# A change to a kernel

A Trainium2 kernel in raw Bass. Each change is traced through the code before it is run; then its result is given, and at the end why.

## The inputs

From the reference program:

~~~python
D_MODEL = 1024
BATCH = 1
SEQ = 512
DEPTH = 2
DEC_BATCH = 8
DEC_SEQ = 1
PAST_LEN = 4096
PAGE_SIZE = 128
N_EVEN = (DEPTH + 1) // 2
N_ODD = DEPTH // 2
EPS = 1e-6
A_HEADS = 4
A_WIDTH = D_MODEL // 2
A_DK = A_WIDTH // A_HEADS
A_DV = A_DK
A_CONV = 4
A_CHUNK = 64
B_HEAD = 64
B_WIDTH = D_MODEL // 2
B_HEADS = B_WIDTH // B_HEAD
B_LORA_W = 64
B_LORA_A = 64
B_LORA_G = 128
B_SHIFT_WIDTH = 3 * B_WIDTH + B_LORA_W + B_LORA_A + B_LORA_G
B_LN_EPS = 64e-5
EVEN_PROJ = 4 * A_WIDTH + 2 * A_HEADS + B_SHIFT_WIDTH
C_DK = 128
C_DV = 128
C_HEADS = D_MODEL // C_DK
C_WIDTH = C_HEADS * C_DK
C_CHUNK = 32
P_HEADS = 8
P_NKEYS = 128
P_NEXPERTS = P_NKEYS * P_NKEYS
P_DKEY = 256
P_TOPK = 16
P_BLOCK = 64
kernel_name = 'hybrid_mlstm_rwkv7_hgrn2_peer_step'
~~~

The reference program's inputs, by name, type and shape:

~~~text
x_prompt: float32 [1, 512, 1024]
x_sample: float32 [8, 1, 1024]
c_prompt: float32 [1, 1024]
c_sample: float32 [8, 1024]
state_mlstm_C: float32 [1, 8, 4, 128, 128]
state_mlstm_n: float32 [1, 8, 4, 128]
state_mlstm_m: float32 [1, 8, 4]
state_mlstm_conv: float32 [1, 8, 3, 1024]
state_rwkv_S: float32 [1, 8, 8, 64, 64]
state_rwkv_shift: float32 [1, 8, 1, 1792]
state_hgrn_S: float32 [1, 8, 8, 128, 128]
norm_mix_g: float32 [2, 1024]
norm_ffn_g: float32 [2, 1024]
norm_final_g: float32 [1024]
ada_w: float32 [2, 1024, 6144]
ada_b: float32 [2, 6144]
even_w_in: float32 [1, 1024, 3848]
even_w_out: float32 [1, 1024, 1024]
mlstm_conv_w: float32 [1, 4, 1024]
mlstm_conv_b: float32 [1, 1024]
mlstm_gate_b: float32 [1, 8]
mlstm_norm_g: float32 [1, 512]
rwkv_mu: float32 [1, 1792]
rwkv_w0: float32 [1, 512]
rwkv_w2: float32 [1, 64, 512]
rwkv_a0: float32 [1, 512]
rwkv_a2: float32 [1, 64, 512]
rwkv_g2: float32 [1, 128, 512]
rwkv_k_k: float32 [1, 512]
rwkv_k_a: float32 [1, 512]
rwkv_r_k: float32 [1, 512]
rwkv_ln_g: float32 [1, 512]
rwkv_ln_b: float32 [1, 512]
odd_w_in: float32 [1, 1024, 4096]
odd_w_out: float32 [1, 1024, 1024]
hgrn_lb_logits: float32 [1, 1024]
hgrn_norm_g: float32 [1, 128]
peer_w_q: float32 [2, 1024, 2048]
peer_keys: float32 [2, 8, 2, 128, 128]
peer_u: float32 [2, 16384, 1024]
peer_v: float32 [2, 16384, 1024]
~~~

## The kernel

This version passes the check below. Parts that the changes do not touch are left out, as marked.

~~~python
from contextlib import ExitStack
import numpy as np
import concourse.bass as bass
from concourse import mybir
from concourse.alu_op_type import AluOpType as ALU
ACT = mybir.ActivationFunctionType
AX = mybir.AxisListType.X
F32 = mybir.dt.float32
F32R = mybir.dt.float32r
U32 = mybir.dt.uint32
P = 128
D = 1024
DT = D // P
T = 512
TT = T // P
B = 8
# ... lines 17 to 26 left out
NK, NH, TOPK = 128, 8, 16
RING = 3
MU = 256
class Signal:
    def __init__(self, s, name):
        self.sem = s.ctx.enter_context(s.nc.semaphore(name))
        self.base = 0
    def at(self, n):
        return self.base + n
    def close(self, n):
        self.base += n
class Chain(Signal):
    def link(self, eng, ins):
        self.base += 1
        ins.then_inc(self.sem, 1)
        eng.wait_ge(self.sem, self.base)
# ... lines 43 to 50 left out
        for i, (at, size) in enumerate(self.free):
# ... lines 52 to 63 left out
        for at, n in self.free:
# ... lines 65 to 88 left out
    place = []
    count = {"act": 0, "dve": 0}
    for _, _, who, _ in groups:
# ... lines 92 to 94 left out
    through = [max([i + 1 for i, g in enumerate(groups) if g[0] == b]) for b in range(len(blocks))]
# ... lines 96 to 148 left out
def copy(eng, nc, out, in_):
    return nc.scalar.copy(out, in_) if eng is nc.scalar else nc.vector.tensor_copy(out, in_)
def feature_tile(s, b, c0, m, src, engine, drain, kt=DT):
# ... lines 152 to 159 left out
def token_tile(s, b, tile, src, c0, width, engine, drain, kt=DT):
# ... lines 161 to 174 left out
        for src, at in pieces:
# ... lines 176 to 181 left out
ROWS = {}
# ... lines 183 to 192 left out
        at = 0
# ... lines 194 to 201 left out
    rows, xtok = s.rows, s.xtok
    def put(name, src, at=0):
        tile, first, _ = ROWS[name]
# ... lines 205 to 220 left out
    first = [(xtok[:, i, :], io["x_prompt"][0, i * P:(i + 1) * P, :]) for i in range(TT)]
# ... lines 222 to 233 left out
        def keep(out, pattern, base, mult, op, in_=o, fill=0.0):
            pool_ins = nc.gpsimd.affine_select(out=out, in_=in_, pattern=pattern, base=base,
                                               channel_multiplier=mult, compare_op=op, fill=fill)
            s.pool_chain.link(pool, pool_ins)
# ... lines 238 to 244 left out
        for dst, src in first:
            sp.dma_start(dst, src).then_inc(s.x_loaded.sem, 16)
        sp.wait_ge(s.consts.sem, s.consts.at(1))
        for dst, src in early:
# ... lines 249 to 259 left out
    begin.dve, begin.pool, begin.sp, begin.act, begin.pe = dve_first, masks, load_x, load_rest, x_there
# ... lines 261 to 281 left out
    tile, first, _ = ROWS[name]
# ... lines 283 to 287 left out
        self.s, self.layer, self.first, self.count = s, layer, first, last - first
        self.ring, self.rows, self.slots = ring, rows, ring.shape[1]
# ... lines 290 to 308 left out
    def keep(self, act, i):
        s = self.s
        act.wait_ge(s.mod_made.sem, s.mod_made.at(i + 1))
        if i >= 2:
            act.wait_ge(s.mod_turned.sem, s.mod_turned.at(i - 1))
        s.nc.scalar.copy(self.rows[:, i % 2, :], s.ps[0:NB, self.made[i], 0:MU]).then_inc(s.mod_kept.sem, 1)
# ... lines 315 to 345 left out
    def close(self):
        s = self.s
        for sem in (s.mod_made, s.mod_kept, s.mod_turned, s.mod_done):
            sem.close(self.count)
        for slot in range(self.slots):
            s.mod_loaded[slot].close(16 * len(range(slot, self.count, self.slots)))
def mix_norm(s, layer, blocks, mods=None):
    nc = s.nc
    ps, x, h = s.ps, s.x, s.h
# ... lines 355 to 420 left out
    for sem, n in ((s.sq_ready, DT), (s.sq_paired, DT // 2), (s.sum_ready, 1), (s.root_ready, 2), (s.xn_ready, DT), (s.gain_ready, 1)):
# ... lines 422 to 464 left out
    begin.sp = begin.act = begin.pe = lambda engine: None
# ... lines 466 to 580 left out
    ps, rw = s.ps, e.rw
    heads = lambda ap: ap.rearrange("p (h t) -> p h t", h=AH)
    at = lambda h: slice(h * P, (h + 1) * P)
# ... lines 584 to 741 left out
    for sem in (s.ml_rows, s.ml_counted):
        sem.close(1)
    s.ml_asked.close(TT - 1)
    for sem in (s.ml_sums, s.ml_masked, s.ml_scored, s.ml_exped, s.ml_keyed, s.ml_outer, s.ml_carried, s.ml_read,
                s.ml_inverse, s.ml_spread, s.ml_kept, s.ml_done):
# ... lines 747 to 749 left out
    ps = s.ps
# ... lines 751 to 825 left out
def head_norm(s, buf, heads, gains, gate, sq, pick, blocks=()):
    nc = s.nc
    ps = s.ps
# ... lines 829 to 891 left out
def residual_projection(s, weight, part, kt=DT):
# ... lines 893 to 911 left out
    link = lambda ins: s.pool_chain.link(pool, ins)
# ... lines 913 to 915 left out
        link(nc.gpsimd.affine_select(out=o, in_=ones, pattern=[[-n, P // n], [0, n]], base=0,
                                     channel_multiplier=1, compare_op=ALU.is_ge, fill=0.0))
        ins = nc.gpsimd.affine_select(out=o, in_=o, pattern=[[n, P // n], [0, n]], base=n - 1,
                                      channel_multiplier=-1, compare_op=ALU.is_ge, fill=0.0)
# ... lines 920 to 922 left out
    link = lambda ins: s.dve_chain.link(dve, ins)
# ... lines 924 to 951 left out
    ps = s.ps
# ... lines 953 to 960 left out
        for i, (_, _, n, dst) in enumerate(e.stores):
# ... lines 962 to 979 left out
    begin.sp, begin.act, begin.pe, begin.dve, begin.pool = loads, curves, lora_there, squares, cleared
# ... lines 981 to 1071 left out
def rwkv_samples(s, e):
    nc = s.nc
    ps, xb = s.ps, e.xb
# ... lines 1075 to 1079 left out
    with nc.Block() as block:
# ... lines 1081 to 1122 left out
        def _(dve):
# ... lines 1124 to 1129 left out
            for b in range(B):
                S = e.S[:, b]
                row = [row_of(b, i).rearrange("p (a k) -> p a k", a=4) for i in range(5)]
# ... lines 1133 to 1198 left out
def rwkv_chunks(s, e):
    nc = s.nc
    ps, xb = s.ps, e.xb
    chunk_rows = (slice(0, 64), slice(64, P))
    heads = [(i % 2, 64 * (i // 2)) for i in range(4)]
    def place(x, blk):
# ... lines 1205 to 1213 left out
    def products(pe, x):
        mm, b = nc.tensor.matmul, 4 * x
# ... lines 1216 to 1218 left out
        for blk in range(TT):
# ... lines 1220 to 1222 left out
            def both(bank, lhs, rhs):
# ... lines 1224 to 1331 left out
    def sums(dve, x):
# ... lines 1333 to 1341 left out
        for blk in range(TT):
# ... lines 1343 to 1345 left out
            done = lambda ins: ins.then_inc(did.sem, 1)
# ... lines 1347 to 1408 left out
    def copies(act, x):
# ... lines 1410 to 1412 left out
        for blk in range(TT):
            tl, t, chunks = place(x, blk)
            pe_of = lambda n: act.wait_ge(made.sem, made.at(CHAIN_PE * blk + n))
            done = lambda ins: ins.then_inc(did.sem, 1)
# ... lines 1417 to 1451 left out
    def alternate(stream, engine):
        first, second = stream(engine, 0), stream(engine, 1)
# ... lines 1454 to 1472 left out
    ps, xb = s.ps, e.xb
# ... lines 1474 to 1522 left out
    ps = s.ps
# ... lines 1524 to 1611 left out
    e.S, e.rows, e.sprod, e.sa = e.take([P, B, 4, 64], [P, 5, 512], [P, 4, 64], [P, 4])
# ... lines 1613 to 1635 left out
HC = 2 * NH
HK = NH * TOPK
GT = 16
GJ = 8
TJ = 2
NG = NK // GJ
# ... lines 1642 to 1648 stand in the diff
    if n % TJ == 0:
        dve.wait_ge(q.u_loaded[slot].sem, q.u_loaded[slot].at(128 * (pair // 2 + 1)))
# ... lines 1651 to 1671 left out
def peer_start(s, q, layer):
    nc = s.nc
    ps, x, h = s.ps, s.x, s.h
# ... lines 1675 to 1679 left out
    with nc.Block() as block:
        @block.sync
        def _(sp):
# ... lines 1683 to 1698 left out
            sp.wait_ge(q.hrow_kept.sem, q.hrow_kept.at(1))
            sp.dma_start(s.hrow_dram, q.hrow.rearrange("b k p -> b (k p)")).then_inc(q.hrow_stored.sem, 16)
            for k in range(HC):
                if k % 2 == 1 and WQ + k // 2 < HC // 2:
                    load_w(WQ + k // 2)
# ... lines 1704 to 1716 stand in the diff
            mm = nc.tensor.matmul
            def scores(k):
                pe.wait_ge(q.q_act.sem, q.q_act.at(k + 1))
                pe.wait_ge(q.q_dve.sem, q.q_dve.at(k + 1))
# ... lines 1721 to 1728 stand in the diff
                ins.then_inc(q.sc_made.sem, 1)
                group = k // 4
                if k % 4 == 0 and group >= 2:
                    pe.wait_ge(q.ss_kept.sem, q.ss_kept.at(group - 1))
                if k == 0:
                    pe.wait_ge(q.hrow_kept.sem, q.hrow_kept.at(1))
# ... lines 1735 to 1775 left out
        def _(act):
# ... lines 1777 to 1780 left out
            for j, part in enumerate((left, right)):
                act.wait_ge(s.sum_ready.sem, s.sum_ready.at(1 + j))
                a.activation(s.rstd[:, part], ps[:, j, 0:widths[j]], ACT.Sqrt, bias=s.small[:, 0:1],
                             scale=1.0 / D).then_inc(s.root_ready.sem, 1)
            for j in range(2):
                for k in range(DT):
                    act.wait_ge(q.xn.sem, q.xn.at(2 * j + k // 4 + 1))
# ... lines 1788 to 1800 stand in the diff
                    if group >= 2:
                        act.wait_ge(q.ss_stored[group % 2].sem, q.ss_stored[group % 2].at(16))
                    a.copy(q.ssc[:, group % 2], ps[0:B, 6 + group % 2, :]).then_inc(q.ss_kept.sem, 1)
            for k in range(HC):
                act.wait_ge(q.asked.sem, q.asked.at(k + 1))
                a.copy(q.qT[:, k % 2, left], ps[:, bank(k), 0:widths[0]]).then_inc(q.q_act.sem, 1)
# ... lines 1807 to 1817 left out
        def _(dve):
# ... lines 1819 to 1826 left out
            for j, part in enumerate((left, right)):
# ... lines 1828 to 1830 left out
                for k in (0, 4):
                    v.tensor_tensor(h[:, k:k + 4, part], x[:, k:k + 4, part], four, ALU.mult).then_inc(q.xn.sem, 1)
            dve.wait_ge(q.xn.sem, q.xn.at(4))
            link(v.tensor_tensor(h[:, :, T:N], h[:, :, T:N], s.modA[:, :, 1:NB], ALU.mult))
            v.tensor_tensor(h[:, :, T:N], h[:, :, T:N], shift[:, :, 1:NB], ALU.add).then_inc(q.h_side.sem, 1)
            for g in range(4):
# ... lines 1837 to 1849 stand in the diff
                if k == 0:
# ... lines 1851 to 1858 stand in the diff
                        v.tensor_tensor(q.hs[:, 1, d, :], q.hp[:, d, :], q.hs[:, 0, d, :].bitcast(F32),
                                        ALU.subtract).then_inc(q.hs_low.sem, 1)
# ... lines 1861 to 1879 stand in the diff
        some = range(a, min(a + 8, rows))
        tmp = lambda i: work[:, i - a, 0:src.shape[2]]
        for i in some:
            ins = v.max(vals[:, i, 0:8], src[:, i, :])
            if i % 4 == 3:
                yield 1.1
        link(ins)
        for i in some:
            v.max_index(idx[:, i, 0:8], vals[:, i, 0:8], src[:, i, :])
            ins = v.match_replace(tmp(i), vals[:, i, 0:8], src[:, i, :], NEG)
            if i % 2 == 1:
                yield 1.2
        link(ins)
        for i in some:
            ins = v.max(vals[:, i, 8:16], tmp(i))
            if i % 4 == 3:
                yield 1.1
        link(ins)
        for i in some:
# ... lines 1899 to 1905 stand in the diff
    f32 = lambda ap: ap.bitcast(F32)
    eq4 = lambda ap: ap.rearrange("p h (k a) -> p h k a", a=TOPK)
    gbuf = q.gbuf.rearrange("p (o a t j) -> p o a t j", o=2, t=GT, j=GJ)
# ... lines 1909 to 1943 stand in the diff
            wide = [n, TOPK, TOPK]
            cand = q.cand[0:n, 0, :].rearrange("p (k a) -> p k a", a=TOPK)
# ... lines 1946 to 1950 left out
            pos, posa, ab = q.pos[0:n, 0], q.posa[0:n, 0], q.ab[0:n, :, 0, :]
# ... lines 1952 to 1967 left out
        def sample_sums():
            n = B * NH
            gate = q.gate[0:n, 0:1]
            while now[0] < exp_unit[TT] + 4:
                yield 0.0
            dve.wait_ge(q.exped.sem, q.exped.at(TT + 1))
            link(v.tensor_reduce(q.best[0:n, 0, :], gate[:, 0, :], AX, ALU.add))
            link(v.reciprocal(q.best[0:n, 0], q.best[0:n, 0]))
            v.tensor_scalar(r.gate[:], gate[:, 0, :], q.best[0:n, 0, 0:1], None, ALU.mult).then_inc(q.s_picked.sem, 1)
            unit["picked"] = now[0]
            unit["gather"] = now[0] + 3
            yield 1.0
            link(v.memset(r.hidm[:], 0.0))
            while now[0] < unit["gather"] + 3:
                yield 0.0
            for t in range(B):
                if t == 4:
                    while now[0] < dot_unit[3] + 4:
                        yield 0.0
                dve.wait_ge(q.us_loaded[t % 4].sem, q.us_loaded[t % 4].at(16 * (t // 4 + 1)))
                dve.wait_ge(q.xb_loaded[t % 4].sem, q.xb_loaded[t % 4].at(16 * (t // 4 + 1)))
                link(v.tensor_tensor(xb_of[t % 4], rows_of[:, t % 4], xb_of[t % 4], ALU.mult))
                v.tensor_reduce(r.hid[:, t:t + 1], xb_of[t % 4], AX, ALU.add).then_inc(q.s_dotted.sem, 1)
                dot_unit[t] = now[0]
                yield 2.3
            while now[0] < dot_unit[B - 1] + 4:
                yield 0.0
            dve.wait_ge(q.s_gelu.sem, q.s_gelu.at(1))
            dve.wait_ge(q.s_turned.sem, q.s_turned.at(32))
            v.tensor_tensor(r.hidm[:][:, 0:B * B:B + 1], r.hid[:], r.gateT[:],
                            ALU.mult).then_inc(q.s_weighted.sem, 1)
            unit["sums"] = now[0]
            while now[0] < unit["sums"] + 9:
                yield 0.0
            dve.wait_ge(q.s_summed.sem, q.s_summed.at(B))
            v.tensor_copy(flat[:, 0:512], ps[0:B, 6, :])
            v.tensor_copy(flat[:, 512:D], ps[0:B, 7, :]).then_inc(q.s_flat.sem, 1)
            unit["flat"] = now[0]
            while now[0] < unit["flat"] + 4:
                yield 0.0
            dve.wait_ge(q.s_columns.sem, q.s_columns.at(1))
            link(v.tensor_tensor(s.tmp8[:], ps[:, 6, 0:DT * B].rearrange("p (k b) -> p k b", k=DT),
# ... lines 2010 to 2037 stand in the diff
            v.tensor_copy(q.best[:], q.gate[:, :, 0:1])
            v.tensor_copy(q.ab[:, 0], q.posa)
            link(v.tensor_copy(q.ab[:, 1], q.pos))
            v.tensor_tensor(q.gate[:], q.gate[:], q.best[:].to_broadcast([P, NH, TOPK]),
                            ALU.subtract).then_inc(q.shifted.sem, 1)
            exp_unit[t] = now[0]
            yield 1.5
            topf = q.topf[:].rearrange("p (h c) a -> p c h a", c=2)
            for c in range(2):
# ... lines 2047 to 2052 left out
                if c == 0 and t:
                    dve.wait_ge(q.picks_turned.sem, q.picks_turned.at(t))
# ... lines 2055 to 2059 left out
            link(v.reciprocal(q.best[:], q.best[:]))
            v.tensor_tensor(q.picked[:, 2, :].rearrange("p (h k) -> p h k", h=NH), q.gate[:],
# ... lines 2062 to 2077 stand in the diff
            act.wait_ge(q.hid_stored[n % 2].sem, q.hid_stored[n % 2].at(16 * (n // 2)))
        nc.scalar.activation(q.hid[:, n % 2, :], ps[:, n % 2, :], ACT.Gelu_apprx_tanh).then_inc(q.gelu_ready.sem, 1)
# ... lines 2080 to 2110 stand in the diff
        for t in range(B):
            sum_unit[t] = unit["sums"] - 1 if t < 4 else unit["sums"] + 5
        @block.gpsimd
        def _(pool):
# ... lines 2115 to 2120 stand in the diff
                    if n == (unit["gather"] if t < 4 else dot_unit[t - 4] + 1):
                        if t < 4:
# ... lines 2123 to 2140 left out
        def _(pe):
            mm = nc.tensor.matmul
            for n in range(NK + LEAD + 1):
# ... lines 2144 to 2170 left out
                if n == unit["flat"]:
                    pe.wait_ge(q.s_flat.sem, q.s_flat.at(1))
                    for k in range(DT):
                        ins = nc.tensor.transpose(ps[:, 6, k * B:(k + 1) * B], flat[:, k * P:(k + 1) * P], s.ident[0:B, 0:B])
# ... lines 2175 to 2186 stand in the diff
            for n in range(NK + LEAD + 2):
                if 1 <= n <= NK:
                    gelu(act, n - 1)
                for t in range(TT + 1):
                    if exp_unit[t] + 1 == n:
                        act.wait_ge(q.shifted.sem, q.shifted.at(t + 1))
                        gate = q.gate[:] if t < TT else q.gate[0:B * NH, 0, :]
                        nc.scalar.activation(gate, gate, ACT.Exp).then_inc(q.exped.sem, 1)
# ... lines 2195 to 2205 left out
                if n == NK - 2:
                    act.wait_ge(q.gates_made.sem, q.gates_made.at(QUADS))
# ... lines 2208 to 2211 left out
        def _(sp):
            def store_hidden(n):
# ... lines 2214 to 2226 stand in the diff
            assert first_gates < NK - 2 * TJ
            for n in range(NK + 1):
# ... lines 2229 to 2249 stand in the diff
                    sp.dma_start(s.pick_dram.rearrange("t (h k) -> t h k", h=NH).rearrange("t h k -> (t h) k"),
                                 r.idx[:]).then_inc(q.s_stored.sem, 16)
                    sp.dma_start(s.pgate_dram.rearrange("t (h k) -> t h k", h=NH).rearrange("t h k -> (t h) k"),
                                 r.gate[:]).then_inc(q.s_stored.sem, 16)
                    for t in range(4):
                        sp.dma_start(xb_of[t], s.hrow_dram[t:t + 1, :].to_broadcast([P, D])).then_inc(q.xb_loaded[t].sem, 16)
# ... lines 2256 to 2280 left out
            sp.wait_ge(q.u_ready.sem, q.u_ready.at(NK))
            for n in range(1, 4):
                sp.wait_ge(q.hid_stored[n % 2].sem, q.hid_stored[n % 2].at(16 * (n // 2 + 1)))
                load_hidden(s, q, sp, n)
            for i in range(2):
# ... lines 2286 to 2292 stand in the diff
        sem.close(n)
# ... lines 2294 to 2307 stand in the diff
    part = group % 2
    sp.dma_start(q.g[:, part], s.gate_dram[group]).then_inc(q.g_loaded[part].sem, 16)
# ... lines 2310 to 2327 left out
def gate_rows(s, q, dve, n):
    part = (n // GJ) % 2
# ... lines 2330 to 2342 left out
def peer_outputs(s, q, layer):
    nc = s.nc
    ps = s.ps
    f32 = lambda ap: ap.bitcast(F32)
    with nc.Block() as block:
# ... lines 2348 to 2370 left out
        def _(dve):
# ... lines 2372 to 2374 left out
            if layer < LAYERS - 1:
                gate = mod_part(s, 5)
# ... lines 2377 to 2390 left out
    for sem in (q.v_high, q.v_ready, q.gated, q.w_high, q.w_ready, q.out_sum):
# ... lines 2392 to 2398 left out
def peer(s, layer):
    q = s.peer
    s.close_arena()
    with ExitStack() as both:
# ... lines 2403 to 2415 stand in the diff
            with ExitStack() as first:
                whole = lambda name, shape: s.sb(f"{name}{layer}", shape, first)
                q.hp = q.u[:].rearrange("p a b j f -> p (a b j f)").rearrange("p (k t) -> p k t", k=DT)
                q.keys = q.uT[:].rearrange("p a k e -> p (a k) e")
                q.keysT = flat[:, 0:HC * P].rearrange("p (a k) -> p a k", a=HC)
# ... lines 2421 to 2427 stand in the diff
            q.hid = whole("hidden", [P, 2, T])
            q.cand = flat[:, 0:2048].rearrange("p (h c) -> p h c", h=NH)
            q.work = flat[:, 2048:4096].rearrange("p (h c) -> p h c", h=8)
# ... lines 2431 to 2442 stand in the diff
                                       s.sb(f"s_idx{layer}", [n, TOPK], own, U32))
            r.idxT, r.gateT = s.sb(f"s_idxT{layer}", [P, B], own, U32), whole("s_gateT", [P, B])
# ... lines 2445 to 2447 left out
        with ExitStack() as own:
            whole = lambda name, shape: s.sb(f"{name}{layer}", shape, own)
# ... lines 2450 to 2485 left out
    begin.sp = begin.act = begin.pe = lambda engine: None
# ... lines 2487 to 2541 left out
    ps = s.ps
# ... lines 2543 to 2614 left out
    link = lambda ins: s.dve_chain.link(dve, ins)
# ... lines 2616 to 2624 left out
def hgrn_prompt(s, o):
    nc = s.nc
    ps = s.ps
# ... lines 2628 to 2631 left out
    part = lambda buf, u: buf[:, 4 * units[u][1]:4 * units[u][1] + 4, units[u][0] * P:(units[u][0] + 1) * P]
# ... lines 2633 to 2761 left out
    wmod, rows = o.take([P, 2, DT, MU], [NB, 2, MU])
# ... lines 2763 to 2774 left out
    o.A, o.S = o.take([P, 2, 4, P], [P, CH, P])
# ... lines 2776 to 2783 left out
def final_output(s, f):
    nc = s.nc
    ps, x = s.ps, s.x
    f.y, f.squares, f.gain = f.take([P, TT + 1, D], [P, 2 * TT + 2, 512], [P, D])
    f.sums, f.scale = f.take([P, TT + 1, 2], [P, TT + 1])
    updated, turned, squared, rooted, scaled = s.xn_ready, s.filled, s.sq_ready, s.root_ready, s.act_drained
    summed = s.sum_ready
    gate = mod_part(s, 5)
    rows = lambda t: P if t < TT else B
    place = lambda t: (t, 4 + t) if t < TT else (0, 4)
    def root(act, t):
        act.wait_ge(summed.sem, summed.at(t + 1))
        part = f.scale[0:rows(t), t:t + 1]
        nc.scalar.activation(part, part, ACT.Sqrt).then_inc(rooted.sem, 1)
    with nc.Block() as block:
# ... lines 2799 to 2838 left out
        def _(dve):
# ... lines 2840 to 2845 left out
            for t in range(TT + 1):
                n = rows(t)
                first, second = place(t)
# ... lines 2849 to 2853 left out
                for half in range(2):
                    part = slice(512 * half, 512 * half + 512)
# ... lines 2856 to 2893 left out
    e.nq, e.inv, e.erow, e.rest = e.take([P, TT - 1, AH, P], [P, 2, AH, P], [P, 2, T], [P, 2, P])
# ... lines 2895 to 2905 left out
    rows = lambda i: s.out[i].rearrange("o b j (k p) -> (o b j k) p", p=P)
# ... lines 2907 to 2917 left out
def build(nc, io, out):
    with ExitStack() as ctx:
        s = State()
        s.nc, s.ctx, s.io, s.out = nc, ctx, io, out
        def sb(name, shape, scope=ctx, dt=F32):
            return scope.enter_context(nc.sbuf_tensor(name, shape, dt))
        s.sb = sb
# ... lines 2925 to 2967 left out
        s.dve_chain, s.act_chain, s.pool_chain = Chain(s, "dve_chain"), Chain(s, "act_chain"), Chain(s, "pool_chain")
        s.ps = ctx.enter_context(nc.psum_tensor("ps", [P, 8, 512], F32))
# ... lines 2970 to 2972 left out
        s.modA, s.sc = sb("modA", [P, DT, NB]), sb("sc", [P, DT, NB])
# ... lines 2974 to 2978 left out
        s.iota = sb("iota", [P, P])
# ... lines 2980 to 2990 left out
        s.ones512, s.rows, s.xtok = front.take([P, 1024], [P, ROW_TILES, P], [P, TT + 1, D])
        wmod, rows = front.take([P, 8, DT, MU], [NB, 2, MU])
        first = Mods(s, 0, 0, 8, wmod, rows, bank_pairs(2, 3, 4, 5, 8))
        load_rows(s, first)
        mix_norm(s, 0, even_blocks(s), first)
# ... lines 2996 to 3002 stand in the diff
        s.peer = q = Buffers(None)
# ... lines 3004 to 3010 stand in the diff
        q.hs_high = Signal(s, "hs_high")
        q.hs_low = Signal(s, "hs_low")
        q.keys_loaded = Signal(s, "keys_loaded")
        q.keys_made = Signal(s, "keys_made")
        q.keys_kept = Signal(s, "keys_kept")
        q.asked = Signal(s, "asked")
        q.q_act = Signal(s, "q_act")
        q.q_dve = Signal(s, "q_dve")
        q.ss_made = Signal(s, "ss_made")
        q.ss_kept = Signal(s, "ss_kept")
        q.hrow_made = Signal(s, "hrow_made")
# ... lines 3022 to 3028 stand in the diff
        q.chosen = Signal(s, "chosen")
        q.gates_made = Signal(s, "gates_made")
        q.onehot = Signal(s, "onehot")
        q.weighed = Signal(s, "weighed")
        q.routed = Signal(s, "routed")
        q.shifted = Signal(s, "shifted")
        q.exped = Signal(s, "exped")
        q.picks = Signal(s, "picks")
# ... lines 3037 to 3041 left out
        q.gates_copied = Signal(s, "gates_copied")
# ... lines 3043 to 3059 left out
        q.sc_loaded = [Signal(s, f"sc_loaded{i}") for i in range(2)]
# ... lines 3061 to 3082 left out
def kernel(**inputs):
# ... lines 3084 to 3089 left out
    for name in _INS:
        a = _np.ascontiguousarray(inputs[name])
        arrays[f"in_{name}_dram"] = a
        io[name] = nc.dram_tensor(f"in_{name}_dram", a.shape, _mybir.dt.from_np(a.dtype), kind="ExternalInput").ap()
# ... lines 3094 to 3097 left out
~~~

## The check

Each version is built for the chip and then run in the instruction-level simulator with its race detector on. The run must end, and the outputs must be finite and agree with the reference within bounds. A version can fail by a data race, a semaphore race, a deadlock, NaN or inf, wrong values, a read of memory that it has not written, or a refusal by the build. The simulator fills memory that was never written with NaN and refuses most reads of bytes that still belong to an earlier tile.

## Change 1, to the kernel above

~~~diff
--- before.py
+++ after.py
@@ -1642,7 +1642,11 @@
 NEG = -3.0e38
 QUADS = T // 4
 LEAD = 2
-GATE_RING = 6
+GATE_RING = 4
+QUAD_RATE = 1.22
+SPILL = 2
+ADD_LAG = 3
+UNIT_WORK = 4.4
 WQ = 4
 def turn_u(s, q, dve, n):
     slot, pair = (n // TJ) % 2, n // TJ
@@ -1704,13 +1708,9 @@
                 if k in (8, 10):
                     sp.wait_ge(q.hs_low.sem, q.hs_low.at(DT))
                     load_u(s, q, sp, layer, (k - 8) // 2)
-                kept = q.sc_act if k % 2 == 0 else q.sc_dve
-                sp.wait_ge(kept.sem, kept.at(k // 2 + 1))
-                sp.dma_start(s.score_dram[2:4].rearrange("t p c -> p t c")[:, :, k * P:(k + 1) * P],
-                             q.sc[:, k % 4]).then_inc(q.sc_stored[k % 4].sem, 16)
                 if k % 4 == 3:
                     sp.wait_ge(q.ss_kept.sem, q.ss_kept.at(k // 4 + 1))
-                    sp.dma_start(s.score_dram[TT, 0:B, 512 * (k // 4):512 * (k // 4) + 512],
+                    sp.dma_start(s.score_dram[:, 512 * (k // 4):512 * (k // 4) + 512],
                                  q.ssc[:, (k // 4) % 2]).then_inc(q.ss_stored[(k // 4) % 2].sem, 16)
         @block.tensor
         def _(pe):
@@ -1721,8 +1721,7 @@
                 if k == 0:
                     pe.wait_ge(q.keys_kept.sem, q.keys_kept.at(4))
                 if k >= 2:
-                    kept = q.sc_act if k % 2 == 0 else q.sc_dve
-                    pe.wait_ge(kept.sem, kept.at(k // 2))
+                    pe.wait_ge(q.sc_act.sem, q.sc_act.at(k - 1))
                 for t in range(TT):
                     ins = mm(ps[:, 4 + k % 2, t * P:(t + 1) * P], q.qT[:, k % 2, t * P:(t + 1) * P], q.keysT[:, k, :],
                              start=True, stop=True)
@@ -1788,13 +1787,10 @@
                     a.activation(h[:, k, 256 * j:256 * j + 256], h[:, k, 256 * j:256 * j + 256], ACT.Identity,
                                  bias=shift[:, k, 0:1], scale=s.modA[:, k, 0:1]).then_inc(q.h_made.sem, 1)
             def keep(k):
-                if k % 2 == 0:
-                    act.wait_ge(q.sc_made.sem, q.sc_made.at(k + 1))
-                    halves = ps[:, 4, :].rearrange("p (a t k) -> p a t k", a=2, t=2)
-                    a.copy(q.scores[:, :, k, :], halves[:, 0])
-                    if k >= 4:
-                        act.wait_ge(q.sc_stored[k % 4].sem, q.sc_stored[k % 4].at(16 * (k // 4)))
-                    a.copy(q.sc[:, k % 4], halves[:, 1]).then_inc(q.sc_act.sem, 1)
+                act.wait_ge(q.sc_made.sem, q.sc_made.at(k + 1))
+                if k >= 4:
+                    act.wait_ge(q.ranked.sem, q.ranked.at(k - 3))
+                a.copy(q.scores[:, k % 4], ps[:, 4 + k % 2, :].rearrange("p (t k) -> p t k", t=TT)).then_inc(q.sc_act.sem, 1)
                 if k % 4 == 3:
                     group = k // 4
                     act.wait_ge(q.ss_made.sem, q.ss_made.at(group + 1))
@@ -1837,13 +1833,6 @@
                 dve.wait_ge(q.keys_made.sem, q.keys_made.at(g + 1))
                 v.tensor_copy(q.keysT[:, 4 * g:4 * g + 4, :],
                               ps[:, 4 + g, :].rearrange("p (a b) -> p a b", a=4)).then_inc(q.keys_kept.sem, 1)
-            def keep(k):
-                dve.wait_ge(q.sc_made.sem, q.sc_made.at(k + 1))
-                halves = ps[:, 5, :].rearrange("p (a t k) -> p a t k", a=2, t=2)
-                v.tensor_copy(q.scores[:, :, k, :], halves[:, 0])
-                if k >= 4:
-                    dve.wait_ge(q.sc_stored[k % 4].sem, q.sc_stored[k % 4].at(16 * (k // 4)))
-                v.tensor_copy(q.sc[:, k % 4], halves[:, 1]).then_inc(q.sc_dve.sem, 1)
             for k in range(HC):
                 dve.wait_ge(q.asked.sem, q.asked.at(k + 1))
                 v.tensor_copy(q.qT[:, k % 2, right], ps[:, bank(k) + 1, 0:widths[1]]).then_inc(q.q_dve.sem, 1)
@@ -1851,8 +1840,6 @@
                     dve.wait_ge(q.hrow_made.sem, q.hrow_made.at(1))
                     v.tensor_copy(q.hrow, ps[0:B, 6:8, :].rearrange("p g (a b) -> p (g a) b", b=P)).then_inc(
                         q.hrow_kept.sem, 1)
-                elif k % 2 == 0:
-                    keep(k - 1)
                 if 4 <= k < 8:
                     for d in (2 * k - 8, 2 * k - 7):
                         dve.wait_ge(q.hs_high.sem, q.hs_high.at(d + 1))
@@ -1861,19 +1848,20 @@
                 if k in (12, 13):
                     dve.wait_ge(q.hrow_stored.sem, q.hrow_stored.at(16))
                     turn_u(s, q, dve, k - 12)
-            keep(HC - 1)
+                if k >= 2:
+                    for _ in rank(s, q, dve, k - 2):
+                        pass
         @block.gpsimd
         def _(pool):
             for n in range(2):
                 low_u(s, q, pool, n)
     for sem, n in ((s.sq_ready, DT), (s.sq_paired, DT // 2), (s.sum_ready, 2), (s.root_ready, 3), (q.xn, 4), (q.h_made, 2 * DT), (q.h_side, 1),
                    (q.h_turned, 16 * 16), (q.hs_high, DT), (q.hs_low, DT), (q.keys_loaded, 16 * NH), (q.keys_made, 4),
-                   (q.keys_kept, 4), (q.asked, HC), (q.q_act, HC), (q.q_dve, HC), (q.sc_made, HC), (q.sc_act, HC // 2),
-                   (q.sc_dve, HC // 2), (q.ss_made, 4), (q.ss_kept, 4), (q.hrow_made, 1), (q.hrow_kept, 1)):
+                   (q.keys_kept, 4), (q.asked, HC), (q.q_act, HC), (q.q_dve, HC), (q.sc_made, HC), (q.ss_made, 4), (q.ss_kept, 4), (q.hrow_made, 1), (q.hrow_kept, 1)):
         sem.close(n)
     for i in range(WQ):
         q.wq_loaded[i].close(16 * HC // 2 // WQ)
-def top16_rows(s, dve, vals, idx, src, work, rows):
+def top16_rows(s, dve, vals, idx, src, work, rows, done=None):
     v = s.nc.vector
     link = lambda ins: s.dve_chain.link(dve, ins)
     for a in range(0, rows, 8):
@@ -1899,7 +1887,13 @@
             ins = v.max_index(idx[:, i, 8:16], vals[:, i, 8:16], tmp(i))
             if i % 4 == 3:
                 yield 1.2
-        link(ins)
+        if done is None:
+            link(ins)
+        else:
+            ins.then_inc(done.sem, 1)
+def rank(s, q, dve, k):
+    dve.wait_ge(q.sc_act.sem, q.sc_act.at(k + 1))
+    yield from top16_rows(s, dve, q.top[:, :, k, :], q.topi[:, :, k, :], q.scores[:, k % 4], q.ranks, TT, q.ranked)
 def peer_hidden(s, q, layer):
     nc = s.nc
     ps = s.ps
@@ -1909,35 +1903,21 @@
     u_rows = s.io["peer_u"].rearrange("l e d -> (l e) d")
     v_rows = s.io["peer_v"].rearrange("l e d -> (l e) d")
     r = q.rs
-    rows_of = q.scores[:].rearrange("p o (e b) k -> p (o e) (b k)", b=8)
+    rows_of = q.region.rearrange("p (r d) -> p r d", r=4)
+    s_scores = q.region[0:B * NH, 0:2 * P].rearrange("p (c k) -> p c k", c=2)
     xb_of = [q.cand[:].rearrange("p h c -> p (h c)")[:, 0:D], q.cand[:].rearrange("p h c -> p (h c)")[:, D:2 * D],
              q.work[:].rearrange("p h c -> p (h c)")[:, 0:D], q.work[:].rearrange("p h c -> p (h c)")[:, D:2 * D]]
     flat = q.cand[0:B].rearrange("p h c -> p (h c)")[:, 0:D]
-    exp_unit, pick_unit, quad_unit, dot_unit, sum_unit, unit = {}, {}, {}, {}, {}, {}
+    exp_unit, pick_unit, quad_unit, add_unit, dot_unit, sum_unit, unit = {}, {}, {}, {}, {}, {}, {}
     now = [0]
     def routing(dve):
         v = nc.vector
         link = lambda ins: s.dve_chain.link(dve, ins)
-        def settle(t):
-            dve.wait_ge(q.picks_turned.sem, q.picks_turned.at(t + 1))
-            v.tensor_copy(q.choice[:, :, t * P:(t + 1) * P],
-                          ps[:, 6, 0:3 * P].rearrange("p (i t) -> p i t", i=3)).then_inc(q.chosen.sem, 1)
-            dve.wait_ge(q.chosen.sem, q.chosen.at(t + 1))
-        def onehots(t):
-            for k in range(t * P // 4, (t + 1) * P // 4):
-                if k >= GATE_RING:
-                    dve.wait_ge(q.gates_made.sem, q.gates_made.at(k - GATE_RING + 1))
-                eight = [P, 2, 4, P]
-                v.tensor_tensor(q.hot[:, k % GATE_RING], s.iota[:].unsqueeze(1).unsqueeze(1).to_broadcast(eight),
-                                q.choice[:, 0:2, 4 * k:4 * k + 4].unsqueeze(3).to_broadcast(eight),
-                                ALU.is_equal).then_inc(q.onehot.sem, 1)
-                quad_unit[k] = now[0]
-                yield 1.3
         def sample_routing():
             n = B * NH
-            dve.wait_ge(q.sc_loaded[0].sem, q.sc_loaded[0].at(32))
-            top, topi, topf, gate = q.top[0:n, 0:2], q.topi[0:n, 0:2], q.topf[0:n, 0:2], q.gate[0:n, 0:1]
-            yield from top16_rows(s, dve, top, topi, q.scores[0:n, 0, 0:2, :], q.work[0:n], 2)
+            dve.wait_ge(q.sc_loaded[0].sem, q.sc_loaded[0].at(16))
+            top, topi, topf, gate = q.top[0:n, 0, 0:2], q.topi[0:n, 0, 0:2], q.topf[0:n, 0:2], q.gate[0:n, 0:1]
+            yield from top16_rows(s, dve, top, topi, s_scores, q.work[0:n], 2)
             yield 2.0
             v.tensor_copy(topf, topi).then_inc(q.routed.sem, 1)
             dve.wait_ge(q.routed.sem, q.routed.at(TT + 1))
@@ -2010,28 +1990,22 @@
                                  mod_part(s, 5)[:, :, 1:NB], ALU.mult))
             v.tensor_tensor(s.x[:, :, T:N], s.x[:, :, T:N], s.tmp8[:], ALU.add)
             yield 0.5
+        dve.wait_ge(q.hrow_stored.sem, q.hrow_stored.at(16))
+        for i in range(2):
+            dve.wait_ge(q.ss_stored[i].sem, q.ss_stored[i].at(32))
+        for k in range(HC - SPILL, HC):
+            yield from rank(s, q, dve, k)
+        dve.wait_ge(q.ranked.sem, q.ranked.at(HC))
         for t in range(TT):
-            if t == 0:
-                dve.wait_ge(q.hrow_stored.sem, q.hrow_stored.at(16))
-                for i in range(4):
-                    dve.wait_ge(q.sc_stored[i].sem, q.sc_stored[i].at(16 * HC // 4))
-                for i in range(2):
-                    dve.wait_ge(q.ss_stored[i].sem, q.ss_stored[i].at(32))
-            if t >= 2:
-                dve.wait_ge(q.sc_loaded[t % 2].sem, q.sc_loaded[t % 2].at(16))
-            yield from top16_rows(s, dve, q.top[:], q.topi, q.scores[:, t % 2], q.work[:], HC)
             four = [P, NH, TOPK, TOPK]
-            top = q.top[:].rearrange("p (h c) a -> p c h a", c=2)
-            ins = v.tensor_copy(q.topf[:], q.topi)
+            top = q.top[:, t].rearrange("p (h c) a -> p c h a", c=2)
+            ins = v.tensor_copy(q.topf[:], q.topi[:, t])
             ins.then_inc(q.routed.sem, 1)
             dve.wait_ge(q.routed.sem, q.routed.at(t + 1))
             yield 0.4
             link(v.tensor_tensor(eq4(q.cand[:]), top[:, 0].unsqueeze(3).to_broadcast(four),
                                  top[:, 1].unsqueeze(2).to_broadcast(four), ALU.add))
             yield 2.3
-            if t:
-                settle(t - 1)
-                yield 0.6
             yield from top16_rows(s, dve, q.gate[:], q.pos, q.cand[:], q.work[:], NH)
             link(v.tensor_scalar(q.posa, q.pos, 4, None, ALU.logical_shift_right))
             link(v.tensor_scalar(q.pos, q.pos, 15, None, ALU.bitwise_and))
@@ -2062,16 +2036,37 @@
                             q.best[:].to_broadcast([P, NH, TOPK]), ALU.mult).then_inc(q.picks.sem, 1)
             pick_unit[t] = now[0]
             yield 1.0
-            if 0 < t < TT - 1:
-                yield from onehots(t - 1)
         yield from sample_routing()
-        settle(TT - 1)
-        sums = sample_sums()
-        for t in (TT - 2, TT - 1):
-            for cost in onehots(t):
-                yield cost + next(sums, 0.0)
-        for cost in sums:
-            yield cost
+        while len(settled) < TT:
+            yield 0.0
+        yield from sample_sums()
+    settled = []
+    def settle(dve, t):
+        v = nc.vector
+        dve.wait_ge(q.picks_turned.sem, q.picks_turned.at(t + 1))
+        part = slice(t * P, (t + 1) * P)
+        v.tensor_copy(q.choice[:, 0:2, part], ps[:, 6, 0:2 * P].rearrange("p (i t) -> p i t", i=2))
+        s.dve_chain.link(dve, v.tensor_copy(q.choice[:, 2, part].bitcast(F32R), ps[:, 6, 2 * P:3 * P]))
+        v.tensor_tensor(q.choice[:, 3, part], ps[:, 6, 2 * P:3 * P], q.choice[:, 2, part], ALU.subtract).then_inc(q.chosen.sem, 1)
+        dve.wait_ge(q.chosen.sem, q.chosen.at(t + 1))
+        settled.append(t)
+    def compare(dve, k):
+        if k >= GATE_RING:
+            dve.wait_ge(q.gates_made.sem, q.gates_made.at(k - GATE_RING + 1))
+        eight = [P, 2, 4, P]
+        nc.vector.tensor_tensor(q.hot[:, k % GATE_RING, 0:3:2], s.iota[:].unsqueeze(1).unsqueeze(1).to_broadcast(eight),
+                                q.choice[:, 0:2, 4 * k:4 * k + 4].unsqueeze(3).to_broadcast(eight),
+                                ALU.is_equal).then_inc(q.onehot.sem, 1)
+    def quad_parts(k):
+        first = 2 + 2 * (k % 2)
+        return ps[:, first:first + 2, :].rearrange("p b (t w) -> p (b t) w", w=2 * P)
+    def gate_place(k):
+        return gbuf[:, (k // 4) % 2].rearrange("p a t j -> p t a j")[:, 4 * (k % 4):4 * (k % 4) + 4]
+    def add_low(dve, k):
+        dve.wait_ge(q.gates_copied.sem, q.gates_copied.at(k + 1))
+        place = gate_place(k)
+        nc.vector.tensor_tensor(place, quad_parts(k)[:, :, P:2 * P].rearrange("p t (a j) -> p t a j", j=GJ), place,
+                                ALU.add).then_inc(q.gates_added.sem, 1)
     def gelu(act, n):
         act.wait_ge(q.hidden_sum.sem, q.hidden_sum.at(n + 1))
         if n >= 2:
@@ -2080,31 +2075,50 @@
     def weigh(act, k):
         act.wait_ge(q.onehot.sem, q.onehot.at(k + 1))
         for i in range(4):
-            row = q.hot[:, k % GATE_RING, 0, i, :]
-            ins = nc.scalar.mul(row, row, q.choice[:, 2, 4 * k + i:4 * k + i + 1])
+            ins = nc.scalar.mul(q.hot[:, k % GATE_RING, 1, i, :], f32(q.hot[:, k % GATE_RING, 2, i, :]),
+                                q.choice[:, 2, 4 * k + i:4 * k + i + 1])
         ins.then_inc(q.weighed.sem, 1)
+    def weigh_low(pool, k):
+        pool.wait_ge(q.weighed.sem, q.weighed.at(k + 1))
+        rest = q.hot[:, k % GATE_RING, 2]
+        nc.gpsimd.tensor_tensor(rest, f32(rest), q.choice[:, 3, 4 * k:4 * k + 4].unsqueeze(2).to_broadcast([P, 4, P]),
+                                ALU.mult).then_inc(q.lowered.sem, 1)
     def gates_out(act, k):
         group, part = k // 4, (k // 4) % 2
         act.wait_ge(q.gates_made.sem, q.gates_made.at(k + 1))
         if k % 4 == 0 and group >= 2:
             act.wait_ge(q.gates_stored[part].sem, q.gates_stored[part].at(16 * (group // 2)))
-        nc.scalar.copy(gbuf[:, part].rearrange("p a t j -> p t a j")[:, 4 * (k % 4):4 * (k % 4) + 4],
-                       ps[:, 2 + k % 4, :].rearrange("p (t a j) -> p t a j", t=4, j=GJ)).then_inc(q.gates_copied.sem, 1)
+        nc.scalar.copy(gate_place(k), quad_parts(k)[:, :, 0:P].rearrange("p t (a j) -> p t a j", j=GJ)).then_inc(
+            q.gates_copied.sem, 1)
     with nc.Block() as block:
         @block.vector
         def _(dve):
             work = routing(dve)
-            credit = 0.0
+            quads, due = 0, 0.0
             for n in range(NK):
                 now[0] = n
                 if n >= 2:
                     turn_u(s, q, dve, n)
-                credit = min(credit + 4.0, 4.0)
+                credit = UNIT_WORK
+                for t in range(TT):
+                    if pick_unit.get(t, NK) + 2 == n:
+                        settle(dve, t)
+                        credit -= 0.6
+                for k in range(quads):
+                    if quad_unit[k] + ADD_LAG == n:
+                        add_low(dve, k)
+                        credit -= 0.7
+                due = min(due + QUAD_RATE, 2.0)
+                while due >= 1.0 and quads < QUADS and quads // (QUADS // TT) in settled:
+                    compare(dve, quads)
+                    quad_unit[quads] = n
+                    quads, due, credit = quads + 1, due - 1.0, credit - 1.45
                 while credit > 0:
                     spent = next(work, None)
                     if spent is None:
                         break
-                    credit -= spent if spent > 0 else 4.0
+                    credit -= spent if spent > 0 else UNIT_WORK
+            assert quads == QUADS
             assert next(work, None) is None
             gate_rows(s, q, dve, 0)
             low_w(s, q, dve, 0)
@@ -2115,6 +2129,9 @@
             for n in range(NK):
                 if n >= 2:
                     low_u(s, q, pool, n)
+                for k in range(QUADS):
+                    if quad_unit[k] == n:
+                        weigh_low(pool, k)
                 if n == NK - 1:
                     low_v(s, q, pool, 0)
                 for t in range(B):
@@ -2175,12 +2192,13 @@
                     ins.then_inc(q.s_columns.sem, 1)
                 for k in range(QUADS):
                     if quad_unit[k] == n + 1 or (n == 0 and quad_unit[k] < 1):
-                        pe.wait_ge(q.weighed.sem, q.weighed.at(k + 1))
-                        if k >= 4:
-                            pe.wait_ge(q.gates_copied.sem, q.gates_copied.at(k - 3))
+                        pe.wait_ge(q.lowered.sem, q.lowered.at(k + 1))
+                        if k >= 2:
+                            pe.wait_ge(q.gates_added.sem, q.gates_added.at(k - 1))
                         for i in range(4):
-                            ins = mm(ps[:, 2 + k % 4, i * P:(i + 1) * P], q.hot[:, k % GATE_RING, 0, i, :],
-                                     q.hot[:, k % GATE_RING, 1, i, :], start=True, stop=True)
+                            ins = mm(ps[:, 2 + 2 * (k % 2) + i // 2, (i % 2) * 256:(i % 2) * 256 + 256],
+                                     q.hot[:, k % GATE_RING, 0, i, :], q.hot[:, k % GATE_RING, 1:3, i, :],
+                                     start=True, stop=True)
                         ins.then_inc(q.gates_made.sem, 1)
         @block.scalar
         def _(act):
@@ -2214,13 +2232,11 @@
                 sp.wait_ge(q.gelu_ready.sem, q.gelu_ready.at(n + 1))
                 sp.dma_start(s.hid_dram[n], q.hid[:, n % 2, :]).then_inc(q.hid_stored[n % 2].sem, 16)
             def store_gates(group):
-                sp.wait_ge(q.gates_copied.sem, q.gates_copied.at(4 * group + 4))
+                sp.wait_ge(q.gates_added.sem, q.gates_added.at(4 * group + 4))
                 sp.dma_start(s.gate_dram.rearrange("a i (g t) j -> g i a (t j)", t=GT)[group],
                              gbuf[:, group % 2].rearrange("p a t j -> p a (t j)")).then_inc(
                                  q.gates_stored[group % 2].sem, 16)
             sp.wait_ge(q.hrow_stored.sem, q.hrow_stored.at(16))
-            for i in range(4):
-                sp.wait_ge(q.sc_stored[i].sem, q.sc_stored[i].at(16 * HC // 4))
             for i in range(2):
                 sp.wait_ge(q.ss_stored[i].sem, q.ss_stored[i].at(32))
             first_gates = max(unit["flat"], quad_unit[QUADS - 1]) + 3
@@ -2229,21 +2245,16 @@
                 if n:
                     store_hidden(n - 1)
                 for group in range(QUADS // 4):
-                    if quad_unit[4 * group + 3] == n:
+                    if quad_unit[4 * group + 3] + 1 == n:
                         store_gates(group)
                 for pair in range(2, NK // TJ):
                     if n == max(0, TJ * pair - 5):
                         sp.wait_ge(q.turned.sem, q.turned.at(TJ * (pair - 1)))
                         load_u(s, q, sp, layer, pair)
-                for t in (2, 3):
-                    if n == exp_unit[t - 2] + 1:
-                        sp.wait_ge(q.routed.sem, q.routed.at(t - 1))
-                        sp.dma_start(q.scores[:, t % 2], s.score_dram[t].rearrange("p (a k) -> p a k", a=HC)).then_inc(
-                            q.sc_loaded[t % 2].sem, 16)
-                if n == exp_unit[TT - 1] + 1:
-                    sp.wait_ge(q.routed.sem, q.routed.at(TT - 1))
-                    sp.dma_start(q.scores[0:B * NH, 0, 0:2, :].rearrange("p c k -> p (c k)"),
-                                 s.score_dram[TT, 0:B, :].rearrange("t (h a) -> t h a", h=NH).rearrange(
+                if n == exp_unit[0]:
+                    sp.wait_ge(q.ranked.sem, q.ranked.at(HC))
+                    sp.dma_start(s_scores.rearrange("p c k -> p (c k)"),
+                                 s.score_dram.rearrange("t (h a) -> t h a", h=NH).rearrange(
                                      "t h a -> (t h) a")).then_inc(q.sc_loaded[0].sem, 16)
                 if n == unit["picked"] - 1:
                     sp.wait_ge(q.s_picked.sem, q.s_picked.at(1))
@@ -2286,7 +2297,8 @@
                 sp.wait_ge(q.hid_stored[i].sem, q.hid_stored[i].at(16 * NK // 2))
     assert quad_unit[QUADS - 1] < NK - 6
     for sem, n in ((q.turned, NK), (q.u_high, NK), (q.u_ready, NK), (q.hidden_sum, NK), (q.gelu_ready, NK),
-                   (q.onehot, QUADS), (q.weighed, QUADS), (q.gates_made, QUADS), (q.gates_copied, QUADS), (q.picks, TT), (q.picks_turned, TT),
+                   (q.onehot, QUADS), (q.weighed, QUADS), (q.lowered, QUADS), (q.gates_made, QUADS), (q.gates_copied, QUADS),
+                   (q.gates_added, QUADS), (q.sc_act, HC), (q.ranked, HC), (q.picks, TT), (q.picks_turned, TT),
                    (q.chosen, TT), (q.shifted, TT + 1), (q.exped, TT + 1), (q.routed, TT + 1), (q.s_picked, 1), (q.s_stored, 32),
                    (q.s_turned, 32), (q.s_dotted, B), (q.s_gelu, 1), (q.s_weighted, 1), (q.s_summed, B), (q.s_flat, 1),
                    (q.s_columns, 1)):
@@ -2294,14 +2306,12 @@
     q.sc_loaded[0].close(16)
     q.hrow_stored.close(16)
     for i in range(4):
-        q.sc_stored[i].close(16 * HC // 4)
         q.xb_loaded[i].close(32)
         q.us_loaded[i].close(32)
         q.vs_loaded[i].close(32)
     for i in range(2):
         q.ss_stored[i].close(32)
         q.u_loaded[i].close(128 * NK // TJ // 2)
-        q.sc_loaded[i].close(16)
         q.hid_stored[i].close(16 * NK // 2)
         q.gates_stored[i].close(16 * QUADS // 8)
 def load_gates(s, q, sp, group):
@@ -2403,13 +2413,17 @@
         q.g = s.sb(f"gates{layer}", [P, 2, T, GJ], both)
         q.u, q.uT = s.sb(f"u_rows{layer}", [P, 2, 4, TJ, 256], both), s.sb(f"u_turned{layer}", [P, 2, DT, P], both)
         flat = q.g[:, 1].rearrange("p t j -> p (t j)")
-        q.scores = q.g[:, 0].rearrange("p t j -> p (t j)").rearrange("p (o a k) -> p o a k", o=2, a=HC)
+        q.region = q.g[:, 0].rearrange("p t j -> p (t j)")
+        q.scores = q.region[:, 0:2048].rearrange("p (r t k) -> p r t k", r=4, t=TT)
+        q.top = q.region[:, 2048:3072].rearrange("p (t a k) -> p t a k", t=TT, a=HC)
+        q.topi = q.region[:, 3072:4096].rearrange("p (t a k) -> p t a k", t=TT, a=HC).bitcast(U32)
         with ExitStack() as home:
-            q.hot = s.sb(f"onehots{layer}", [P, GATE_RING, 2, 4, P], home)
-        hots = q.hot[:].rearrange("p r c i e -> p (r c i e)")
+            q.hot = s.sb(f"onehots{layer}", [P, GATE_RING, 3, 4, P], home, F32R)
+        with ExitStack() as home:
+            hots = s.sb(f"w_q_first{layer}", [P, GATE_RING * 12 * P], home)[:]
         q.vs = [s.sb(f"first_v{layer}", [P, 2, D], both, F32R)[:]]
         q.ws = [s.sb(f"first_w{layer}", [P, 2, T], both, F32R)[:]]
-        q.w = [s.sb(f"first_rows{layer}", [P, GATE_RING * 8 * P - 2 * D - 2 * T], both)[:, 0:T]]
+        q.w = [s.sb(f"first_rows{layer}", [P, GATE_RING * 12 * P - 2 * D - 2 * T], both)[:, 0:T]]
         with ExitStack() as own:
             q.hs = s.sb(f"h_parts{layer}", [P, 2, DT, T], own, F32R)
             q.uTs = s.sb(f"u_parts{layer}", [P, 3, 2, DT, P], own, F32R)
@@ -2421,7 +2435,7 @@
                 q.qT = flat[:, 2048:2048 + 2 * N].rearrange("p (a t) -> p a t", a=2)
                 q.wq = [hots[:, 2048 * i:2048 * i + 2048].rearrange("p (k c) -> p k c", k=DT) for i in range(WQ - 1)]
                 q.wq.append(whole("w_q", [P, DT, 256])[:])
-                q.sc = whole("scores_out", [P, 4, 2, P])
+                q.ranks = flat[:, 3088:3088 + TT * P].rearrange("p (t k) -> p t k", t=TT)
                 q.ssc, q.hrow = whole("s_scores_out", [B, 2, 512]), q.uT[0:B, 0]
                 peer_start(s, q, layer)
             whole = lambda name, shape: s.sb(f"{name}{layer}", shape, own)
@@ -2431,12 +2445,11 @@
             q.hid_in = q.uT[:].rearrange("p a k e -> p (a k e)").rearrange("p (n t) -> p n t", n=4)
             third = lambda slot: q.u[:, slot].rearrange("p b j f -> p (b j f)").rearrange("p (j d) -> p j d", j=TJ)
             q.v = [third(0), third(1), None]
-            q.choice = whole("choice", [P, 3, T])
-            q.top, topi, q.topf = whole("top", [P, HC, TOPK]), whole("topi", [P, HC, TOPK]), whole("topf", [P, HC, TOPK])
+            q.choice, q.topf = whole("choice", [P, 4, T]), whole("topf", [P, HC, TOPK])
             q.gate = whole("gate", [P, NH, TOPK])
             pos, posa, q.best = whole("pos", [P, NH, TOPK]), whole("posa", [P, NH, TOPK]), whole("best", [P, NH, 1])
             q.ab, q.picked = whole("ab", [P, 2, NH, TOPK]), whole("picked", [P, 3, HK])
-            q.topi, q.pos, q.posa = (a[:].bitcast(U32) for a in (topi, pos, posa))
+            q.pos, q.posa = (a[:].bitcast(U32) for a in (pos, posa))
             r = q.rs = State()
             n = B * NH
             r.picked, r.gate, r.idx = (whole("s_picked", [n, 2, TOPK]), whole("s_gate", [n, TOPK]),
@@ -2996,7 +3009,7 @@
         front.give()
         s.gate_dram = nc.dram_tensor("gate_matrices", [NG, P, T, GJ], F32).ap()
         s.hid_dram = nc.dram_tensor("hidden_tiles", [NK, P, T], F32).ap()
-        s.score_dram = nc.dram_tensor("score_tiles", [TT + 1, P, HC * P], F32).ap()
+        s.score_dram = nc.dram_tensor("score_rows", [B, HC * P], F32).ap()
         s.hrow_dram = nc.dram_tensor("sample_rows", [B, D], F32).ap()
         s.pick_dram = nc.dram_tensor("sample_picks", [B, HK], U32).ap()
         s.pgate_dram = nc.dram_tensor("sample_gates", [B, HK], F32).ap()
@@ -3004,7 +3017,9 @@
         q.h_turned = Signal(s, "h_turned")
         q.sc_made = Signal(s, "sc_made")
         q.sc_act = Signal(s, "sc_act")
-        q.sc_dve = Signal(s, "sc_dve")
+        q.ranked = Signal(s, "ranked")
+        q.lowered = Signal(s, "lowered")
+        q.gates_added = Signal(s, "gates_added")
         q.xn = Signal(s, "xn")
         q.h_made = Signal(s, "h_made")
         q.h_side = Signal(s, "h_side")
@@ -3022,7 +3037,6 @@
         q.hrow_kept = Signal(s, "hrow_kept")
         q.hrow_stored = Signal(s, "hrow_stored")
         q.wq_loaded = [Signal(s, f"wq_loaded{i}") for i in range(WQ)]
-        q.sc_stored = [Signal(s, f"sc_stored{i}") for i in range(4)]
         q.ss_stored = [Signal(s, f"ss_stored{i}") for i in range(2)]
         q.s_dotted = Signal(s, "s_dotted")
         q.picks_turned = Signal(s, "picks_turned")
~~~

### Trace

1. The diff, in order.
- Constants: `GATE_RING` goes from 6 to 4; `QUAD_RATE`, `SPILL`, `ADD_LAG` and `UNIT_WORK` are new.
- peer_start SP: the `q.sc` stores go. `score_dram` keeps only the sample rows.
- peer_start PE, ACT, DVE: banks 4 and 5 are both drained by ACT into a four-slot `q.scores`. DVE ranks head-part k-2.
- `top16_rows` gets `done`; `rank` is new.
- peer_hidden: `settle`, `compare` and `add_low` run in the DVE unit loop. `weigh_low` is on Pool. The matmuls of the PE quads write 256 columns each in banks 2 to 5.
- SP: gates are stored after `gates_added`. The sample scores load once.
- Closes, allocations (`region`, `hot` as F32R, `ranks`, a four-row `choice`) and signals change.

2. Score ring. `keep(k)` waits `sc_made.at(k+1)` and, for k>=4, `ranked.at(k-3)`. For k=4 that is 1, meaning rank(0) is done, which frees slot 0. For k=15 it is 12, meaning rank(11) is done, slot 3. PE at k waits `sc_act.at(k-1)`, so keep(k-2) has drained the same bank. The pair of DVE and ACT readers becomes one reader, and the removed `sc_dve` wait is covered.

3. Is there a cycle in peer_start? DVE trip k copies `qT` for k, then rank(k-2) waits `sc_act.at(k-1)`. That needs scores(k-2), hence `q_dve.at(k-1)`, already given. ACT keep(15) needs `ranked.at(12)`, given on DVE trip 13. The exact place of ACT's keep call is left out. Ranks 0..13 run here and 14, 15 run through `SPILL`, sixteen in all.

4. `top16_rows` with rows=4 makes one outer trip, so there is one `ranked` increment per rank. The last `max_index` is no longer waited on by DVE itself. The next rank's first `v.max` writes other columns of `q.top`; its `link` waits on a later instruction of the same FIFO queue before `match_replace` rewrites `q.ranks`. Before any reader of `top` outside `top16_rows`, `dve.wait_ge(q.ranked.sem, q.ranked.at(HC))` stands.

5. Bytes of `q.g`. Part 0: scores 0:2048, top 2048:3072, topi 3072:4096, filling 4096 floats. Part 1: keysT 0:2048, qT 2048:3088 (N=520), ranks 3088:3600. `cand` and `work` overlay part 1. The first `cand` write follows the `ranked` wait, and `work` is first touched after it.

6. Sample scores. SP waits `ranked.at(HC)` and loads 64 rows of 256 into region 0:256, where the score slots are dead. The source is [8, 2048], split into 8 by 8 by 256. DVE waits 16 and the close is 16, so the counts meet. Every ss_stored is at 32 before this load. `rows_of` overlays top and topi, but its gather follows `unit["picked"]`, after all four tiles and the sample ranks are consumed; the Pool's own wait is left out.

7. Allocation. `hot` is 4·3·4·128 = 6144 floats, the old one 6·2·4·128 = 6144. `w_q_first` is the same size, and three 2048-float slots fit. `first_rows` is 6144-2048-1024 = 3072, at least T. `choice` grows by 512 floats while `top`, `topi` and `sc` leave, so no space question arises.

8. Quad data path. `compare` writes planes 0 and 2; `weigh` reads plane 2 and writes plane 1 after `onehot`; `weigh_low` rewrites plane 2 after `weighed`; PE waits `lowered`. Each reader follows its writer. Reuse of slot k%4 waits `gates_made.at(k-3)`, so quad k-4 is complete. Operands are in SBUF for Pool, as PSUM is closed to it.

9. Values. `choice[2]` is written through F32R, so it is already rounded, and `choice[3]` is the remainder, read after `dve_chain.link`. PE forms one-hot times high and one-hot times low in adjacent 128-column halves. ACT copies the high half and DVE adds the low half. The sum restores the gate to much more than one rounding.

10. Banks. Quad k uses 2,3 or 4,5; i//2 and (i%2)·256 agree with `quad_parts`, whose strides 512 and 256 merge. Each matmul writes 256 columns, inside one bank. ACT reads after `gates_made`, DVE after `gates_copied`, and PE reuses after `gates_added.at(k-1)`, which is quad k-2. That is guarded by bank, as the Trainium skill's PSUM page asks.

11. Does the PE wait close a cycle? PE iteration m handles quads with quad_unit q=m+1. Due values after a start at 2.0 run 0, 0.22, 0.44, 0.66, 0.88, then a pair. Around a pair, quad k-2 may be at q-1, whose add is in DVE unit q+2 = m+3. To get there DVE needs `turn_u(m+3)`. `uTs` has three slots, so unit m+3 reuses there the slot of unit m, whose hidden product should precede the quads of iteration m; those lines are left out. Compares up to unit q+1 need only quads before k. ACT must have done `gates_out(k-2)`, whose iteration is left out too.

12. A tighter place: `settle` at pick_unit+2 waits `picks_turned`, ahead of the adds of that unit. If PE turned picks of unit p at iteration p, it must first pass iteration p-1, whose quads may wait for an add at unit p+2 when a pair falls at p-1 or p. That would be a cycle. An earlier PE place would avoid it. The PE lines for picks are left out, so this stays an open hazard and not a finding.

13. SP: `store_gates` at quad_unit+1 waits an add at quad_unit+3. Pair loads through iteration q reach 2·pair <= q+5, so `turn_u(q+3)` has its rows. The hidden store for q is already issued, which lets gelu proceed to q+2. No cycle appears in the printed lines.

14. Schedule asserts. Two ranks cost 11.6 and tile 0 about 30, so the first settle falls near unit 10. From there 126 quads at 1.22 take about 103 units, ending near 114. `quad_unit < 122` and first_gates near 117 < 124 hold, unless a tile is late. Tile 1 is needed near unit 35 with over 2 credits a unit, which suffices.

15. Closes: `sc_act` and `ranked` HC, `lowered` and `gates_added` QUADS, and `sc_loaded[0]` only 16. All match the increments of one layer.

16. Weighing. No certain fault stands. The riskiest new access is PE's reuse of banks 2 to 5 after two quads, closed for data by `pe.wait_ge(q.gates_added.sem, q.gates_added.at(k - 1))`. The remaining risk is that this wait and the settle wait form a cycle through unseen PE or ACT placement. The forecast is a pass, with deadlock as the main alternative.

Verdict before the run: it passes the check (chance of passing: 63 in 100).

### Result

The version failed with a data race.

~~~text
RaceCondition: Single-core race (core 0)
READ(choice0) without proper synchronization with prior op WRITE(choice0) which is DVE instruction #1352, but this READ is only synchronized with DVE instructions through #1349.
Prior Instruction I-7983 : DVE TensorCopy out=[dt.float32r@choice0_set+1280:[[2048, 128], [1, 128]]] in=[dt.float32@ps_set+3328:[[4096, 128], [1, 128]]]  update:S[dve_chain]++1
Current Instruction I-7985 : DVE TensorTensor wait:S[dve_chain]>=244 out=[dt.float32@choice0_set+1792:[[2048, 128], [1, 128]]] in=[dt.float32@ps_set+3328:[[4096, 128], [1, 128]], dt.float32@choice0_set+1280:[[2048, 128], [1, 128]]] op=AluOpType.subtract  update:S[chosen]++1
~~~

## Trying a fix

I-7985 is `settle`'s subtract for tile 2: it reads `choice0` at 1280 = 2·512 + 256, which I-7983 (DVE #1352) wrote. Its wait for `dve_chain` 244 covers DVE only through #1349. `top16_rows` creates `ins`, may yield, and calls `link(ins)` only when resumed. The change runs `settle` between. Its link takes 244 for the copy; resuming then attaches an increment to the older `ins` and takes 245. In execution `ins`, likely #1349, brings 244 and the copy brings 245, so the wait passes early. `settle` needs a count that no suspended generator can advance. A separate signal supplies it and also covers any delayed link in unprinted lines; reordering `top16_rows` would not. The printed `compare` and `add_low` make no chain link.

~~~diff
--- before.py
+++ after.py
@@ -2047,5 +2047,6 @@
         part = slice(t * P, (t + 1) * P)
         v.tensor_copy(q.choice[:, 0:2, part], ps[:, 6, 0:2 * P].rearrange("p (i t) -> p i t", i=2))
-        s.dve_chain.link(dve, v.tensor_copy(q.choice[:, 2, part].bitcast(F32R), ps[:, 6, 2 * P:3 * P]))
+        v.tensor_copy(q.choice[:, 2, part].bitcast(F32R), ps[:, 6, 2 * P:3 * P]).then_inc(q.rounded.sem, 1)
+        dve.wait_ge(q.rounded.sem, q.rounded.at(t + 1))
         v.tensor_tensor(q.choice[:, 3, part], ps[:, 6, 2 * P:3 * P], q.choice[:, 2, part], ALU.subtract).then_inc(q.chosen.sem, 1)
         dve.wait_ge(q.chosen.sem, q.chosen.at(t + 1))
@@ -2299,5 +2300,5 @@
     for sem, n in ((q.turned, NK), (q.u_high, NK), (q.u_ready, NK), (q.hidden_sum, NK), (q.gelu_ready, NK),
                    (q.onehot, QUADS), (q.weighed, QUADS), (q.lowered, QUADS), (q.gates_made, QUADS), (q.gates_copied, QUADS),
-                   (q.gates_added, QUADS), (q.sc_act, HC), (q.ranked, HC), (q.picks, TT), (q.picks_turned, TT),
+                   (q.gates_added, QUADS), (q.sc_act, HC), (q.ranked, HC), (q.rounded, TT), (q.picks, TT), (q.picks_turned, TT),
                    (q.chosen, TT), (q.shifted, TT + 1), (q.exped, TT + 1), (q.routed, TT + 1), (q.s_picked, 1), (q.s_stored, 32),
                    (q.s_turned, 32), (q.s_dotted, B), (q.s_gelu, 1), (q.s_weighted, 1), (q.s_summed, B), (q.s_flat, 1),
@@ -3019,4 +3020,5 @@
         q.sc_act = Signal(s, "sc_act")
         q.ranked = Signal(s, "ranked")
+        q.rounded = Signal(s, "rounded")
         q.lowered = Signal(s, "lowered")
         q.gates_added = Signal(s, "gates_added")
~~~

Only the rounded-gate copy raises the new signal, once per tile, so wait t + 1 proves that very copy finished; four increments match the close for each layer. The suspended `dve_chain` link no longer has a competing increment. One semaphore is added, while the change removed five and added three, so the count should fit. Tiles 0 and 1 got through `settle`; a later race or deadlock in the sample path or the second layer could still have been hidden. Chance of passing: 79 in 100.

The patched version passed the check.

The run confirms that a counter of its own closes the race, and that no other fault shows in either layer under the check; the patched version was not run on a chip. It cures the fault: the subtract now waits for its own copy. It asks for no wait beyond the one that the link was meant to make, and costs one semaphore. `top16_rows` still yields before `link(ins)`; linking before the yield is another place to mend. That #1349 is `ins` stays likely.

## Why change 1 failed

The rule is that a wait for a count on `dve_chain` proves a given instruction only if the count cannot be reached without the increment of that instruction or of one that completes after it. An increment that the wait did not count is safe when it is ordered after the wait, or after the increments that the wait counted. Here the increment attached late to the older instruction is ordered after neither. The Trainium skill's VectorE page says why the wait is needed within one engine: the DRAIN does not make a same-engine read-after-write safe, with stale tail columns measured on trn2 in bf16. A chip can be harmed, since the subtract directly follows the copy; this fp32 pair was not run there.

Before the change `settle` made no link and ran inside the generator, between finished links.

The trace in hindsight. Step 9 went wrong. It closed `choice[3]` with "read after `dve_chain.link`", assuming that a link always waits for its own instruction. `Chain.link` does so only if no instruction issued earlier receives its increment later. The loop in `def _(dve)` runs `settle(dve, t)` before `next(work, None)`, so it can fall into such a gap. Step 14 had even placed the first settle near unit 10, while tile 1's work was still to be done.

In the kernel before the change, the `onehots` interleaved with `sums` used only `onehot` and `gates_made`.

Step 4 examined the links but took them in source order, without the suspension. Step 16 then named a cycle as the remaining risk and so left this race out.

The deadlock that steps 12 and 16 kept open is not a fault: the patched version has the same `picks_turned` and `gates_added` waits and completes in the simulator.

To carry over. When code moves out of a generator into the loop that drives it and shares a counted chain with it, check at each yield whether an issued instruction still awaits its `then_inc`. A link made in that gap can be satisfied by the older instruction.
